# A change to a kernel

A Trainium2 kernel in raw Bass. Each change is traced through the code before it is run; then its result is given, and at the end why.

## The inputs

From the reference program:

~~~python
D_MODEL = 1024
BATCH = 1
SEQ = 128
DEPTH = 2
DEC_BATCH = 1
DEC_SEQ = 256
PAST_LEN = 128
GRID_W = 64
HEAD_DIM = 64
ATT_DIM = D_MODEL // 2
RWKV_DIM = D_MODEL // 4
CONV_DIM = D_MODEL // 4
MIX_DIM = ATT_DIM + RWKV_DIM + CONV_DIM
ATT_HEADS = ATT_DIM // HEAD_DIM
ATT_KV_HEADS = 2
ATT_GROUP = ATT_HEADS // ATT_KV_HEADS
KV_DIM = ATT_KV_HEADS * HEAD_DIM
WINDOW = 128
ATT_BLOCK = 128
ROPE_THETA = 10000.0
RWKV_HEADS = RWKV_DIM // HEAD_DIM
W_RANK = 32
A_RANK = 32
G_RANK = 64
RWKV_LNX_EPS = 64e-5
CONV_WIDTH = 3
CONV_GROUPS = CONV_DIM // HEAD_DIM
PEER_HEADS = 8
PEER_NKEYS = 128
PEER_EXPERTS = PEER_NKEYS * PEER_NKEYS
PEER_TOPK = 16
PEER_DKEY = 256
PEER_HALF = PEER_DKEY // 2
PEER_CHUNK = 128
LN_EPS = 1e-5
ALPHA = (2 * DEPTH) ** 0.25
BETA = (8 * DEPTH) ** -0.25
NEG = -1e30
IN_WIDTHS = (ATT_DIM, KV_DIM, KV_DIM,
             RWKV_DIM, RWKV_DIM, RWKV_DIM, 2 * W_RANK, 2 * A_RANK, G_RANK,
             CONV_DIM, CONV_DIM, CONV_DIM)
~~~

The reference program's inputs, by name, type and shape:

~~~text
x_prompt: float32 [1, 128, 1024]
x_sample: float32 [1, 256, 1024]
cache_k: float32 [1, 2, 128, 2, 64]
cache_v: float32 [1, 2, 128, 2, 64]
state_rwkv: float32 [1, 2, 2, 4, 64, 64]
c: float32 [1, 1024]
c_ctx: float32 [1024]
ln_in_g: float32 [1024]
ln_in_b: float32 [1024]
w_ada: float32 [2, 1024, 6144]
b_ada: float32 [2, 6144]
w_in: float32 [2, 1024, 2496]
w_out: float32 [2, 1024, 1024]
att_sink: float32 [2, 8]
rw_w0: float32 [2, 2, 256]
rw_w_up: float32 [2, 2, 32, 256]
rw_a0: float32 [2, 2, 256]
rw_a_up: float32 [2, 2, 32, 256]
rw_g_up: float32 [2, 64, 256]
rw_kk: float32 [2, 256]
rw_ka: float32 [2, 256]
rw_rk: float32 [2, 256]
rw_lnx_g: float32 [2, 256]
rw_lnx_b: float32 [2, 256]
conv_w: float32 [2, 3, 256]
ln1_g: float32 [2, 1024]
ln1_b: float32 [2, 1024]
ln2_g: float32 [2, 1024]
ln2_b: float32 [2, 1024]
peer_wq: float32 [2, 1024, 2048]
peer_subkeys: float32 [2, 8, 2, 128, 128]
peer_u: float32 [2, 16384, 1024]
peer_v: float32 [2, 16384, 1024]
~~~

## The kernel

This version passes the check below. Parts that the changes do not touch are left out, as marked.

~~~python
import numpy as np
import concourse.bass as bass
from concourse import mybir
from concourse.alu_op_type import AluOpType as ALU
from contextlib import ExitStack
ACT = mybir.ActivationFunctionType
AX = mybir.AxisListType
F32, F32R, BF16, U32 = mybir.dt.float32, mybir.dt.float32r, mybir.dt.bfloat16, mybir.dt.uint32
P = 128
D = 1024
KD = D // P
DEPTH = 2
TILES = 3
TOK = TILES * P
SEQ_OF_TILE = (0, 1, 1)
HD = 64
RANK = 32
CHUNK = 64
N_LEVELS = 6
HEADS = 8
N_IN = 20
# ... lines 22 to 25 left out
TOPK = 16
NK = 128
PH = 8
# ... lines 29 to 32 left out
N_ADA, N_PIN, N_POUT, N_PQ, N_PEXP = 24, 10, 4, 8, 128
# ... lines 34 to 50 left out
    def at(self, *name):
        i = self.n[name]
        return i % self.banks, i // self.banks
# ... lines 54 to 58 left out
def norm_steps(nc, dve, link, x, stats, mv, rstd, var_ready, std_ready, count, g, b, out):
    for h in range(2):
        ins = nc.vector.bn_stats(stats[:, 6 * h:6 * h + 6], x[:, 512 * h:512 * h + 512])
    link(ins)
    link(nc.vector.bn_aggr(mv, stats))
    nc.vector.tensor_scalar(mv[:, 1:2], mv[:, 1:2], LN_EPS, None, ALU.add).then_inc(var_ready, 1)
# ... lines 65 to 75 left out
def make_core(nc, ctx, dram):
    c = Core()
    c.nc, c.dram = nc, dram
    sb = lambda name, shape, dt=F32: ctx.enter_context(nc.sbuf_tensor(name, shape, dt))
    sem = lambda name: ctx.enter_context(nc.semaphore(name))
    c.ring = sb("ring", [P, SLOTS, PIECE])
    c.ident = sb("ident", [P, P])
# ... lines 83 to 110 left out
        ins = c.nc.tensor.matmul(out, c.silu[:, k, :], w[:, k, :], start=False, stop=(k == KD - 1))
    ins.then_inc(s.full[b], 1)
def ada_copy(c, s, act, rows, n):
    b, r = s.steps.at("ada", n)
    act.wait_ge(s.full[b], r + 1)
    c.nc.scalar.copy(rows[:, n * NW_ADA:(n + 1) * NW_ADA], s.bank[b][0:2, 0:NW_ADA]).then_inc(s.free[b], 1)
# ... lines 117 to 127 left out
def ada_columns(c, s, dve):
    b, r = s.steps.at("cols")
    dve.wait_ge(s.full[b], r + 1)
    cols = s.bank[b][:, 0:64].rearrange("p (q k s) -> p q k s", q=4, k=KD)
    c.nc.vector.tensor_copy(c.mod_cols[:, 0::2], cols[:, 0::2])
    c.nc.vector.tensor_scalar(c.mod_cols[:, 1::2], cols[:, 1::2], 1.0, None, ALU.add).then_inc(s.free[b], 1)
def store_gates(c, s, act, rows, place, stored):
# ... lines 135 to 137 left out
    for i, q in enumerate((2, 5)):
        act.dma_start(place[i], rows[:, q * D:(q + 1) * D]).then_inc(stored, 16)
    act.wait_ge(stored, 32)
def begin(c):
    nc, dram = c.nc, c.dram
    with ExitStack() as ctx:
        turns = [("ada", n) for n in range(N_ADA)] + [("cols",)]
# ... lines 145 to 149 left out
        S = s.named
        piece_full = [s.sem(f"piece_full{i}") for i in range(SLOTS)]
        x, gb, rows = s.sb("x", [P, TILES, D]), s.sb("gb", [P, 2, D]), s.sb("rows", [2, 6 * D])
        stats, mv, rstd = s.sb("stats", [P, TILES, 12]), s.sb("mv", [P, TILES, 2]), s.sb("rstd", [P, TILES])
        cond, cexp = s.sb("cond", [P, KD, 2]), s.sb("cond_exp", [P, KD, 2])
        with nc.Block() as block:
            @block.sync
            def _(sp):
                sp.dma_start(cond[:, :, :], dram["cond"]).then_inc(S["cond_in"], 16)
                sp.dma_start(rows[0:1, :], dram["b_ada"][0:1]).then_inc(S["bias_in"], 16)
# ... lines 160 to 168 left out
            def _(act):
                act.dma_start(c.ident[:, :], dram["ident"]).then_inc(S["gb_in"], 16)
# ... lines 171 to 175 left out
                nc.scalar.activation(cexp[:, :, :], cond[:, :, :], ACT.Exp, scale=-1.0).then_inc(S["exp_ready"], 1)
# ... lines 177 to 221 left out
class Stage:
    def __init__(self, c, ctx, name, turns, semaphores, banks=8):
        self.nc, self.ctx, self.name = c.nc, ctx, name
        self.steps = Turns(turns, banks)
        self.bank = [ctx.enter_context(c.nc.psum_tensor(f"{name}_bank{i}", [P, 512], F32)) for i in range(banks)]
        self.sems = []
        self.full = [self.sem(f"full{i}") for i in range(banks)]
        self.free = [self.sem(f"free{i}") for i in range(banks)]
        self.named = {n: self.sem(n) for n in semaphores}
    def sem(self, name):
        self.sems.append(self.ctx.enter_context(self.nc.semaphore(f"{self.name}_{name}")))
        return self.sems[-1]
    def sb(self, name, shape, dt=F32):
        return self.ctx.enter_context(self.nc.sbuf_tensor(f"{self.name}_{name}", shape, dt))
def in_order(eng, done):
    count = [0]
    def link(ins):
        count[0] += 1
        ins.then_inc(done, 1)
        eng.wait_ge(done, count[0])
    return link
def project(c, l, pT, att, rw):
    nc, dram = c.nc, c.dram
    turns = [("proj", b) for b in range(N_IN)]
    with ExitStack() as ctx:
        s = Stage(c, ctx, "project", turns, ["w_high", "w_low", "h_high", "h_low"])
        at, bank, full, free, S = s.steps.at, s.bank, s.full, s.free, s.named
        hs = s.sb("hs", [P, 2, KD, TOK], F32R)
        ws = s.sb("ws", [P, 2, 2, PIECE], F32R)
        with nc.Block() as block:
# ... lines 252 to 257 left out
            def _(act):
# ... lines 259 to 261 left out
                for m in range(N_PIN):
                    b, r = at("proj", 2 * m)
                    act.wait_ge(full[b], r + 1)
                    nc.scalar.copy(pT[:, 2 * m, :], bank[b][:, 0:TOK]).then_inc(free[b], 1)
# ... lines 266 to 285 left out
def split_high(c, s, act, first, m, ws, used=None):
# ... lines 287 to 291 left out
    c.nc.scalar.copy(ws[:, m % ws.shape[1], 0, :], c.ring[:, slot(n), :]).then_inc(s.named["w_high"], 1)
# ... lines 293 to 301 left out
def split_rows_high(c, s, act, source, hs, tiles=range(TILES)):
    for t in tiles:
        cols = slice(t * P, (t + 1) * P)
        c.nc.scalar.copy(hs[:, 0, :, cols], source[:, :, cols]).then_inc(s.named["h_high"], 1)
def split_rows_low(c, s, dve, source, hs, tiles=range(TILES)):
    for t in tiles:
        dve.wait_ge(s.named["h_high"], t + 1)
        cols = slice(t * P, (t + 1) * P)
# ... lines 310 to 345 left out
def attention_tables(c, ctx):
    sb = lambda name, shape: ctx.enter_context(c.nc.sbuf_tensor("att_" + name, shape, F32))
# ... lines 348 to 359 left out
def attention(c, l, pT, mixT, tables):
    nc, dram = c.nc, c.dram
    turns = [("rot", b) for b in range(5)] + [("avT",)]
    order = [("scores", 0)] + [part for t in range(1, TILES) for part in (("scores", t), ("values", t - 1))]
    order += [("values", TILES - 1)]
    for what, t in order:
# ... lines 366 to 371 left out
    with ExitStack() as ctx:
        s = Stage(c, ctx, "att", turns, ["k_out", "k_stored", "vdone", "pdone", "adone", "maxed", "expd",
                                         "sums", "scaled", "att_done", "conv_cols", "sink_exp"])
        at, bank, full, free, S = s.steps.at, s.bank, s.full, s.free, s.named
# ... lines 376 to 388 left out
        with nc.Block() as block:
# ... lines 390 to 411 left out
            def _(act):
                b, r = at("avT")
                act.wait_ge(full[b], r + 1)
                nc.scalar.copy(vkey[:, 1:4, :], bank[b][:, 0:TOK].rearrange("p (t n) -> p t n", t=TILES)).then_inc(free[b], 1)
                for what, t in order:
                    nk = 1 if t == 0 else 3
                    if what == "scores":
# ... lines 419 to 422 left out
                        nc.scalar.activation(row[:, t, 3, :], row[:, t, 3, :], ACT.Exp).then_inc(S["expd"], 1)
# ... lines 424 to 482 left out
            def _(pe):
# ... lines 484 to 496 left out
                for what, t in order:
                    if what == "scores":
                        for h in range(HEADS):
                            b, r = at("score", t, h)
                            pe.wait_ge(free[b], r)
                            rows = slice(HD * (h // 4), HD * (h // 4) + HD)
# ... lines 503 to 536 left out
def rwkv_tables(c, ctx):
    sb = lambda name, shape: ctx.enter_context(c.nc.sbuf_tensor("rwkv_" + name, shape, F32))
    a = Tables()
    a.cols, a.w_up, a.g_up = sb("cols", [P, N_COLS]), sb("w_up", [P, 2 * P]), sb("g_up", [HD, 2 * P])
# ... lines 541 to 544 left out
    for tensor, name in ((a.cols, "cols"), (a.w_up, "w_up"), (a.g_up, "g_up")):
# ... lines 546 to 550 left out
def rwkv(c, l, pT, mixT, tables):
    nc, dram = c.nc, c.dram
    turns = [("kk2", g) for g in range(2)]
# ... lines 554 to 579 left out
    with ExitStack() as ctx:
# ... lines 581 to 583 left out
        at, bank, full, free, S = s.steps.at, s.bank, s.full, s.free, s.named
        cols, w_up, g_up, headones = tables.cols, tables.w_up, tables.g_up, tables.headones
# ... lines 586 to 616 left out
        with nc.Block() as block:
            @block.sync
            def _(sp):
                sp.wait_ge(S["zeroed"], 1)
                for d in range(2):
                    for h in range(4):
                        rows = slice(HD * (h % 2), HD * (h % 2) + HD)
                        sp.dma_start(s_init[rows, d, h // 2, rows],
                                     dram["state_T"][bass.ds(l, 1), d, h].rearrange("a p n -> (a p) n")).then_inc(S["states_in"], 16)
                for d in range(2):
                    sp.wait_ge(S["state_out"], 2 * (d + 1))
                    for h in range(4):
                        rows = slice(HD * (h % 2), HD * (h % 2) + HD)
                        sp.dma_start(dram["new_state_T"][bass.ds(l, 1), d, h].rearrange("a p n -> (a p) n"),
                                     state_at(h // 2, 0, 2)[rows, rows]).then_inc(S["states"], 16)
# ... lines 632 to 637 left out
            def _(act):
# ... lines 639 to 645 left out
                for d in range(2):
                    for name, dst, col in (("decay", sig, C_W0), ("rate", rate, C_A0)):
                        for g in range(2):
                            b, r = at(name, d, g)
                            act.wait_ge(full[b], r + 1)
                            nc.scalar.activation(dst[d][:, g, :], bank[b][:, 0:TOK], ACT.Sigmoid,
                                                 bias=cols[:, col + 2 * d + g:col + 2 * d + g + 1]).then_inc(free[b], 1)
                for g in range(2):
                    b, r = at("gate", g)
                    act.wait_ge(full[b], r + 1)
                    nc.scalar.copy(gate[:, g, :], bank[b][:, 0:TOK]).then_inc(free[b], 1)
# ... lines 657 to 662 left out
                def exps(d):
# ... lines 664 to 668 left out
                    nc.scalar.activation(decayC[:, d], tot, ACT.Exp, scale=-DECAY).then_inc(S["adone"], 1)
                    act.wait_ge(S["adone"], d + 1)
                    nc.scalar.activation(t_inc, inc, ACT.Exp, scale=-DECAY).then_inc(S["exps"], 1)
                def tokens(d, g, t):
# ... lines 673 to 675 left out
                    for ch in range(2):
                        rows = slice(CHUNK * ch, CHUNK * ch + CHUNK)
# ... lines 678 to 681 left out
                for n, (g, t) in enumerate(GT):
                    tokens(0, g, t)
                    if n == 2:
                        exps(1)
                for d in range(2):
# ... lines 687 to 691 left out
                    for lev in range(1, N_LEVELS):
                        for g, hh in GH:
                            b, r = at("invY", d, lev, g, hh)
                            act.wait_ge(full[b], r + 1)
                            nc.scalar.copy(Ym[:, g, hh, :, :], bank[b][:, 0:TOK].rearrange("p (t n) -> p t n", t=TILES)).then_inc(free[b], 1)
                    for g, t in GT:
                        b, r = at("GW", d, g, t)
                        act.wait_ge(full[b], r + 1)
                        nc.scalar.copy(GW[:, g, t, :], bank[b][:, 0:2 * P]).then_inc(free[b], 1)
                    for g, t in GT:
                        b, r = at("H", d, g, t)
                        act.wait_ge(full[b], r + 1)
                        nc.scalar.copy(H[:, g, t, :], bank[b][:, 0:P]).then_inc(free[b], 1)
# ... lines 705 to 709 left out
            def _(dve):
                link = in_order(dve, S["vdone"])
                dve.wait_ge(c.rwkv_tables_in, 16 * 7)
                link(nc.vector.tensor_scalar(one_ka[:, :], cols[:, C_KA:C_KA + 2], -1.0, 1.0, ALU.mult, ALU.add))
                for g in range(2):
                    ins = nc.vector.tensor_scalar(kk[:, g, :], k_[:, g, :], cols[:, C_KK + g:C_KK + g + 1], None, ALU.mult)
# ... lines 716 to 722 left out
                link(nc.vector.reciprocal(t_exc, t_exc))
                link(nc.vector.tensor_tensor(kk[:, :, :], kk[:, :, :], t_exc, ALU.mult))
                flat = lambda ap: ap.rearrange("p g n -> p (g n)")
                def running_sums(d):
# ... lines 727 to 730 left out
                    link(nc.vector.tensor_tensor_scan(flat(Lsum[:, :, :]), resets[:, :], flat(sig[d]), 0.0, ALU.mult, ALU.add))
                    if d == 0:
                        nc.vector.tensor_tensor(t_exc, Lsum[:, :, :], sig[d], ALU.subtract).then_inc(S["exps_asked"], 1)
                    else:
                        by_chunk = flat(Lsum[:, :, :]).rearrange("p (k n) -> p k n", n=CHUNK)
                        tot = by_chunk[:, :, CHUNK - 1:CHUNK].to_broadcast([P, 2 * TOK // CHUNK, CHUNK])
                        link(nc.vector.tensor_tensor(flat(t_exc).rearrange("p (k n) -> p k n", n=CHUNK), tot, by_chunk, ALU.subtract))
                        nc.vector.tensor_tensor(t_inc, t_exc, sig[d], ALU.add).then_inc(S["exps_asked"], 1)
                def keys(d):
                    for g in range(2):
                        ins = nc.vector.tensor_scalar(kd[:, g, :], rate[d][:, g, :], cols[:, C_KA + g:C_KA + g + 1],
                                                      one_ka[:, g:g + 1], ALU.mult, ALU.add)
# ... lines 743 to 746 left out
                    else:
                        nc.vector.tensor_tensor(kdsum[:, :, :], kdsum[:, :, :], kd[:, :, :], ALU.add)
                    link(nc.vector.tensor_tensor(rate[d], rate[d], kk[:, :, :], ALU.mult))
                def operands(d):
                    dve.wait_ge(S["exps"], d + 1)
# ... lines 752 to 774 left out
                for d in range(2):
# ... lines 776 to 780 left out
                    def level(lev, g, hh):
                        lm = level_mask[:, d, lev, :].unsqueeze(1).to_broadcast([P, TILES, P])
# ... lines 783 to 785 left out
                    eye = c.ident[:, :].unsqueeze(1).to_broadcast([P, TILES, P])
# ... lines 787 to 789 left out
                    for g, hh in GH:
                        b, r = at("inv0", d, g, hh)
                        dve.wait_ge(full[b], r + 1)
                        nc.vector.tensor_tensor(DT[:, g, hh, :, :], Ak[:, g, hh, :, :], eye, ALU.add)
                        nc.vector.tensor_tensor(Dm[:, g, hh, :, :], bank[b][:, 0:TOK].rearrange("p (t n) -> p t n", t=TILES),
                                                eye, ALU.add).then_inc(free[b], 1)
# ... lines 796 to 799 left out
                    for lev in range(1, N_LEVELS):
                        for g, hh in GH:
                            for name, dst in (("invX", Dm), ("invXT", DT)):
# ... lines 803 to 806 left out
                                nc.vector.tensor_tensor(dst[:, g, hh, :, :], dst[:, g, hh, :, :],
                                                        bank[b][:, 0:TOK].rearrange("p (t n) -> p t n", t=TILES),
                                                        ALU.add).then_inc(free[b], 1)
                            if lev < N_LEVELS - 1:
                                level(lev + 1, g, hh)
                    for g, t in GT:
                        b, r = at("EF", d, g, t)
                        dve.wait_ge(full[b], r + 1)
                        ones2 = headones[:, :].unsqueeze(1).to_broadcast([P, 2, P])
                        eye2 = c.ident[:, :].unsqueeze(1).to_broadcast([P, 2, P])
                        link(nc.vector.tensor_tensor(ET[:, g, t, :, :], bank[b][:, 0:2 * P].rearrange("p (c n) -> p c n", c=2),
                                                     ones2, ALU.mult))
                        nc.vector.tensor_tensor(ET[:, g, t, :, :], ET[:, g, t, :, :], eye2, ALU.add)
# ... lines 820 to 824 left out
                    for g, t in GT:
                        b, r = at("QZ", d, g, t)
                        dve.wait_ge(full[b], r + 1)
                        nc.vector.tensor_tensor(QT[:, g, t, :], bank[b][:, 0:P], AR[d][:, g, 1, tile_cols(t)], ALU.add)
                        if d == 0:
                            ins = nc.vector.tensor_copy(y[:, g, tile_cols(t)], bank[b][:, P:2 * P])
                        else:
                            ins = nc.vector.tensor_tensor(y[:, g, tile_cols(t)], y[:, g, tile_cols(t)], bank[b][:, P:2 * P], ALU.add)
# ... lines 833 to 840 left out
                    for n, (s_, step) in enumerate(scans):
                        chunk = chunks[d, s_][step]
                        t, ch = divmod(chunk, 2)
                        for g in range(2):
                            b, r = at("scan", d, s_, step, g)
                            dve.wait_ge(full[b], r + 1)
                            ycols = slice(chunk * CHUNK, (chunk + 1) * CHUNK)
                            ins = None
                            if step < len(chunks[d, s_]) - 1 or s_ == 0:
                                ins = nc.vector.scalar_tensor_tensor(state_at(g, s_, step + 1), bank[b][:, CHUNK:CHUNK + P],
                                                                     decayC[:, d, g, chunk:chunk + 1], F_at(g, t, ch), ALU.mult, ALU.add)
                            if s_ == 0:
                                ins.then_inc(S["state_out"], 1)
                            nc.vector.tensor_tensor(y[:, g, ycols], y[:, g, ycols], bank[b][:, 0:CHUNK], ALU.add).then_inc(free[b], 1)
# ... lines 855 to 861 left out
                for g in range(2):
                    ins = nc.vector.scalar_tensor_tensor(t_inc[:, g, :], kdsum[:, g, :], cols[:, C_RK + g:C_RK + g + 1],
# ... lines 864 to 869 left out
                for g in range(2):
                    b, r = at("mean", g)
                    dve.wait_ge(full[b], r + 1)
                    nc.vector.scalar_tensor_tensor(y[:, g, :], bank[b][:, 0:TOK], -1.0 / HD, y[:, g, :], ALU.mult, ALU.add).then_inc(free[b], 1)
# ... lines 874 to 877 left out
                for g in range(2):
                    b, r = at("var", g)
                    dve.wait_ge(full[b], r + 1)
                    ins = nc.vector.tensor_scalar(t_exc[:, g, :], bank[b][:, 0:TOK], 1.0 / HD, LNX_EPS, ALU.mult, ALU.add)
                    ins.then_inc(free[b], 1)
                dve.wait_ge(S["var_root"], 1)
                link(nc.vector.reciprocal(t_exc, t_exc))
                link(nc.vector.tensor_tensor(y[:, :, :], y[:, :, :], t_exc, ALU.mult))
                for g in range(2):
                    ins = nc.vector.tensor_scalar(y[:, g, :], y[:, g, :], cols[:, C_LG + g:C_LG + g + 1],
                                                  cols[:, C_LB + g:C_LB + g + 1], ALU.mult, ALU.add)
                link(ins)
                link(nc.vector.tensor_tensor(y[:, :, :], y[:, :, :], t_inv, ALU.add))
# ... lines 891 to 895 left out
            def _(pe):
# ... lines 897 to 904 left out
                for d in range(2):
                    for name, base in (("decay", 0), ("rate", 2 * RANK)):
                        rows = slice(base + RANK * d, base + RANK * d + RANK)
                        for g in range(2):
                            b, r = at(name, d, g)
                            pe.wait_ge(free[b], r)
                            mm(bank[b][:, 0:TOK], w_up[rows, g * P:(g + 1) * P], pT[rows, WAB, :], start=True, stop=True).then_inc(full[b], 1)
# ... lines 912 to 915 left out
                for g in range(2):
                    b, r = at("vT", g)
                    pe.wait_ge(free[b], r)
                    for t in range(TILES):
                        ins = tr(bank[b][:, tile_cols(t)], v_[:, g, tile_cols(t)], c.ident[:, :])
# ... lines 921 to 923 left out
                def grams(d, g, t):
                    b, r = at("tokens", d, g, t)
                    pe.wait_ge(free[b], r)
                    for i, src in enumerate((AR[d][:, g, 0, tile_cols(t)], Bf[d][:, g, tile_cols(t)], Kf[d][:, g, tile_cols(t)])):
                        ins = tr(bank[b][:, tile_cols(i)], src, c.ident[:, :])
                    ins.then_inc(full[b], 1)
                    for hh in range(2):
                        b, r = at("gram", d, g, t, hh)
                        pe.wait_ge(free[b], r)
                        rows = slice(HD * hh, HD * hh + HD)
                        for i, src in enumerate((Bf[d], Kf[d])):
                            ins = mm(bank[b][:, 2 * i * P:2 * (i + 1) * P].rearrange("p (w n) -> p w n", w=2),
                                     src[rows, g, tile_cols(t)], AR[d][rows, g, :, tile_cols(t)], start=True, stop=True)
# ... lines 937 to 940 left out
                for d in range(2):
                    lv = lambda lev, g, hh: 4 * (d * N_LEVELS + lev) + 2 * g + hh + 1
                    for g, hh in GH:
# ... lines 944 to 946 left out
                        for t in range(TILES):
                            ins = tr(bank[b][:, tile_cols(t)], Ak[:, g, hh, t, :], c.ident[:, :])
# ... lines 949 to 1003 left out
                    for g, t in GT:
                        b, r = at("QZ", d, g, t)
                        pe.wait_ge(free[b], r)
                        for hh in range(2):
                            rows = slice(HD * hh, HD * hh + HD)
                            mm(bank[b][rows, 0:P], GW[:, g, t, rows], M[:, g, hh, t, 1, :], start=True, stop=True)
                        for hh in range(2):
                            rows = slice(HD * hh, HD * hh + HD)
                            mm(bank[b][rows, P:2 * P], H[:, g, t, rows], M[:, g, hh, t, 1, :], start=True, stop=False)
                            ins = mm(bank[b][rows, P:2 * P], v_tok[:, t, g * P + HD * hh:g * P + HD * hh + HD],
# ... lines 1014 to 1049 left out
def output(c, l, pT, mixT):
# ... lines 1051 to 1053 left out
    NW = PIECE // KD
    with ExitStack() as ctx:
        s = Stage(c, ctx, "output", parts, ["w_high", "w_low", "h_high", "h_low", "x_in", "vdone", "var_ready",
                                            "std_ready", "normed", "stored"])
        at, bank, full, free, S = s.steps.at, s.bank, s.full, s.free, s.named
# ... lines 1059 to 1062 left out
        with nc.Block() as block:
# ... lines 1064 to 1085 left out
            def _(dve):
# ... lines 1087 to 1093 left out
                for t in range(TILES):
                    for n in range(N_POUT):
# ... lines 1096 to 1098 left out
                        cols = slice(n * NW, (n + 1) * NW)
                        dve.wait_ge(full[b], r + 1)
                        nc.vector.tensor_tensor(part[:, t, cols], bank[b][:, 0:NW], gates[:, SEQ_OF_TILE[t], cols], ALU.mult).then_inc(free[b], 1)
# ... lines 1102 to 1104 left out
                    link(nc.vector.scalar_tensor_tensor(x[:, t, :], x[:, t, :], ALPHA, part[:, t, :], ALU.mult, ALU.add))
# ... lines 1106 to 1141 left out
    x, gates, gb = views
    for t in range(TILES):
        eng.dma_start(x[:, t, :], c.x_dram[t]).then_inc(loaded, 16)
    for i in range(2):
        gate = c.gate_dram[bass.ds(l, 1), which, i]
        eng.dma_start(gates[:, i, :], gate.rearrange("a n -> (a n)").partition_broadcast(P)).then_inc(loaded, 16)
    for i in range(2):
        eng.dma_start(gb[:, i, :], layer_row(c.dram[name], l)[i].partition_broadcast(P)).then_inc(loaded, 16)
SHORT = 4
LONG_ROWS = SHORT * TOPK
CAND = LONG_ROWS + (TOPK - SHORT) * SHORT
def routing(c, l, xs, route):
    nc, dram = c.nc, c.dram
# ... lines 1155 to 1164 stand in the diff
        hT, rows_mod = c.hT, s.sb("rows_mod", [2, 6 * D])
        ws = s.sb("ws", [P, 2, 2, PIECE], F32R)
        qT, keys, sc = s.sb("qT", [P, HP, TOK]), s.sb("keys", [P, HP, NK]), s.sb("sc", [P, HP, TILES, NK])
        top, idx = s.sb("top", [P, HP, TOPK]), s.sb("idx", [P, HP, TOPK], U32)
        spares, used = hT[:, :, :].rearrange("p k n -> p (k n)"), [0]
        def spare(n):
            used[0] += n
            return spares[:, used[0] - n:used[0]]
        cand = spare(PH * CAND).rearrange("p (h n) -> p h n", h=PH)
        best, pos = s.sb("best", [P, PH, TOPK]), s.sb("pos", [P, PH, TOPK], U32)
        shifted = s.sb("shifted", [P, 2, PH * TOPK], U32)
        place = spare(2 * PH * TOPK).rearrange("p (w k) -> p w k", w=2)
        posf, start = spare(PH * TOPK), spare(PH * TOPK)
        iota16 = s.sb("iota16", [P, TOPK])
        pick = s.sb("pick", [P, 2, PH * TOPK, TOPK])
        chosen = spare(3 * PH * TOPK).rearrange("p (w k) -> p w k", w=3)
        rows = s.sb("rows", [P, 2, PH])
        rest, gT = spare(TOK), spare(TOK)
        idxf = [spare(HP * TOPK).rearrange("p (h k) -> p h k", h=HP) for _ in range(2)]
        def picks(w):
            return pick[:, w, :, :].rearrange("p (h k) a -> p h k a", h=PH)
        def tables(t, w):
            found = idxf[t % 2].rearrange("p (h two) k -> p h two k", two=2)[:, :, w, :]
            return found.unsqueeze(2).to_broadcast([P, PH, TOPK, TOPK])
        with nc.Block() as block:
            @block.gpsimd
            def _(pool):
                link = in_order(pool, S["pdone"])
                for t in range(TILES):
# ... lines 1194 to 1197 left out
                    for w in range(2):
                        link(nc.gpsimd.tensor_tensor(picks(w), picks(w), tables(t, w), ALU.mult))
                        n = TOPK // 2
                        while n > 1:
                            link(nc.gpsimd.tensor_tensor(pick[:, w, :, 0:n], pick[:, w, :, 0:n], pick[:, w, :, n:2 * n], ALU.add))
                            n //= 2
                        if t > 0:
                            b, r = at("route", t - 1)
                            pool.wait_ge(full[b], r + 1)
                        ins = nc.gpsimd.tensor_tensor(chosen[:, w, :].unsqueeze(2), pick[:, w, :, 0:1], pick[:, w, :, 1:2], ALU.add)
                    ins.then_inc(S["indexed"], 1)
            @block.sync
            def _(sp):
                refill(c, s, sp, l, AT_Q, N_PQ)
                for n in range(AT_ADA + SLOTS, AT_EXP + SLOTS):
                    b, r = at("ada", n - SLOTS - AT_ADA)
# ... lines 1214 to 1216 left out
            def _(act):
                act.dma_start(rows_mod[0:1, :], dram["b_ada"][NEXT:NEXT + 1]).then_inc(S["bias_in"], 16)
                act.dma_start(keys[:, :, :], layer_row(dram["subkeys_T"], l)).then_inc(S["keys_in"], 16)
                act.dma_start(iota16[:, :], dram["iota16"]).then_inc(S["keys_in"], 16)
                split_high(c, s, act, AT_Q, 0, ws)
                split_rows_high(c, s, act, hT, xs)
                split_high(c, s, act, AT_Q, 1, ws)
                for n in range(HP):
                    b, r = at("q", n)
                    act.wait_ge(full[b], r + 1)
                    nc.scalar.copy(qT[:, n, :], bank[b][:, 0:TOK]).then_inc(free[b], 1)
                    if n % 2 == 1 and n // 2 + 2 < N_PQ:
                        split_high(c, s, act, AT_Q, n // 2 + 2, ws, at("q", n))
                for t in range(TILES):
                    for n in range(HP // 4):
# ... lines 1232 to 1247 stand in the diff
                link = in_order(dve, S["vdone"])
                V = nc.vector
                split_low(c, s, dve, AT_Q, 0, ws)
# ... lines 1251 to 1256 stand in the diff
                    for n in range(HP // 4):
                        b, r = at("sc", t, n)
                        dve.wait_ge(free[b], r + 1)
                    for r8 in range(2):
                        part = slice(8 * r8, 8 * r8 + 8)
                        for n in range(HP):
                            ins = V.max(top[:, n, part], sc[:, n, t, :])
                        link(ins)
                        for n in range(HP):
                            ins = V.max_index(idx[:, n, part], top[:, n, part], sc[:, n, t, :])
# ... lines 1267 to 1272 stand in the diff
                    half0, half1, long = tops[:, :, 0, :], tops[:, :, 1, :], [P, PH, SHORT, TOPK]
                    V.tensor_tensor(cand[:, :, 0:LONG_ROWS].rearrange("p h (a b) -> p h a b", a=SHORT),
                                    half0[:, :, 0:SHORT].unsqueeze(3).to_broadcast(long),
                                    half1.unsqueeze(2).to_broadcast(long), ALU.add)
                    short = [P, PH, TOPK - SHORT, SHORT]
                    ins = V.tensor_tensor(cand[:, :, LONG_ROWS:CAND].rearrange("p h (a b) -> p h a b", b=SHORT),
                                          half0[:, :, SHORT:TOPK].unsqueeze(3).to_broadcast(short),
                                          half1[:, :, 0:SHORT].unsqueeze(2).to_broadcast(short), ALU.add)
                    link(ins)
                    for r8 in range(2):
                        part = slice(8 * r8, 8 * r8 + 8)
                        for h in range(PH):
                            ins = V.max(best[:, h, part], cand[:, h, :])
                        link(ins)
                        for h in range(PH):
                            ins = V.max_index(pos[:, h, part], best[:, h, part], cand[:, h, :])
                        if r8 == 0:
                            for h in range(PH):
                                ins = V.match_replace(cand[:, h, :], best[:, h, part], cand[:, h, :], NEG)
                        link(ins)
                    flat = pos[:, :, :].rearrange("p h k -> p (h k)")
                    V.tensor_copy(posf[:, :], flat)
                    V.tensor_scalar(shifted[:, 0, :], flat, 4, None, ALU.logical_shift_right)
                    link(V.tensor_scalar(shifted[:, 1, :], flat, 2, None, ALU.logical_shift_right))
                    link(V.tensor_copy(place[:, :, :], shifted[:, :, :]))
                    link(V.scalar_tensor_tensor(place[:, 0, :], place[:, 1, :], float(LONG_ROWS // SHORT - SHORT), place[:, 0, :],
                                                ALU.subtract, ALU.max))
                    link(V.tensor_scalar(start[:, :], place[:, 0, :], float(SHORT), float(LONG_ROWS - SHORT * SHORT), ALU.mult, ALU.add))
                    link(V.scalar_tensor_tensor(start[:, :], place[:, 0, :], float(TOPK), start[:, :], ALU.mult, ALU.min))
                    if t > 0:
                        b, r = at("route", t - 1)
                        dve.wait_ge(full[b], r + 1)
                    link(V.tensor_tensor(place[:, 1, :], posf[:, :], start[:, :], ALU.subtract))
                    numbers = iota16[:, :].unsqueeze(1).to_broadcast([P, PH * TOPK, TOPK])
                    if t > 0:
                        dve.wait_ge(S["indexed"], t)
                    for w in range(2):
                        ins = V.tensor_tensor(pick[:, w, :, :], place[:, w, :].unsqueeze(2).to_broadcast([P, PH * TOPK, TOPK]),
                                              numbers, ALU.is_equal)
                        if w == (0 if t == TILES - 1 else 1):
                            ins.then_inc(S["counted"], 1)
                    if t == TILES - 1:
                        link(ins)
                        link(V.tensor_tensor(picks(1), picks(1), tables(t, 1), ALU.mult))
# ... lines 1317 to 1329 stand in the diff
                link(V.tensor_copy(route[:, 2, :], gT[:, :]))
                link(V.tensor_tensor(rest[:, :], gT[:, :], route[:, 2, :], ALU.subtract))
                link(V.tensor_copy(route[:, 3, :], rest[:, :]))
                V.tensor_tensor(route[:, 4, :], rest[:, :], route[:, 3, :], ALU.subtract)
                ada_columns(c, s, dve)
            @block.tensor
            def _(pe):
                pe.wait_ge(S["h_low"], TILES)
                for n in range(HP):
                    weight_blocks_times_h(c, s, pe, n, at("q", n), ws, xs)
                pe.wait_ge(S["keys_in"], 32)
                for n in range(HP):
                    b, r = at("q", n)
                    pe.wait_ge(free[b], r + 1)
                for t in range(TILES):
                    for n in range(HP // 4):
                        b, r = at("sc", t, n)
                        pe.wait_ge(free[b], r)
                        for i in range(4):
                            ins = nc.tensor.matmul(bank[b][:, i * P:(i + 1) * P], qT[:, 4 * n + i, t * P:(t + 1) * P],
# ... lines 1350 to 1367 stand in the diff
    nc, dram = c.nc, c.dram
    STEPS = NK
    BT = TOK // JG
    UN = 4
    with ExitStack() as ctx:
        sem = lambda name: ctx.enter_context(nc.semaphore("exp_" + name))
        sb = lambda name, shape, dt=F32: ctx.enter_context(nc.sbuf_tensor("exp_" + name, shape, dt))
        Us, Vs = sb("Us", [P, 2, 2, D], F32R), sb("Vs", [P, 2, D], F32R)
        spare = c.hT[:, :, :].rearrange("p k n -> p (k n)")
        gel, wa = spare[:, 0:TOK], spare[:, TOK:2 * TOK]
        Ai = spare[:, 2 * TOK:2 * TOK + BT * NK].bitcast(BF16).rearrange("p (b t n) -> p b t n", b=2, t=BT)
        was = sb("was", [P, 2, 2, TOK], F32R)
        Bj = sb("Bj", [P, 2, 4, BT, JG], BF16)
        iota = sb("iota", [P, NK + JG], BF16)
# ... lines 1382 to 1406 left out
        with nc.Block() as block:
# ... lines 1408 to 1420 left out
            def _(pool):
                nc.gpsimd.memset(was[:, 1, :, :].bitcast(F32), 0.0).then_inc(zeroed, 1)
                nc.gpsimd.memset(Vs[:, :, :].bitcast(F32), 0.0).then_inc(zeroed, 1)
                def scale_one_hot(m, it8, u):
                    tok = it8 * (UN * BT) + u * BT
                    pool.wait_ge(bj_hot, m + 1)
                    for i in range(3):
                        ins = nc.gpsimd.tensor_tensor(Bj[:, u % 2, 1 + i, :, :], Bj[:, u % 2, 0, :, :],
                                                      route[:, 2 + i, bass.ds(tok, BT)].unsqueeze(2).to_broadcast([P, BT, JG]), ALU.mult)
# ... lines 1430 to 1434 left out
                def step(it, it8, chunk, u, j, last):
# ... lines 1436 to 1438 left out
                    for h in range(2):
                        cols = slice(512 * h, 512 * h + 512)
                        pool.wait_ge(v_hi, 2 * j + (h + 1))
                        nc.gpsimd.tensor_tensor(Vs[:, 1, cols], part_of(q, u)[:, cols], Vs[:, 0, cols].bitcast(F32),
# ... lines 1443 to 1445 left out
            def _(act):
                def step(it, it8, chunk, u, j, last):
# ... lines 1448 to 1453 left out
                    nc.scalar.copy(was[:, u % 2, 0, :], wa[:, :]).then_inc(wa_hi, 1)
                    q = V_PIECE[u // 2]
                    act.wait_ge(c.ring_full[at_slot(q)], have(q, it))
                    for h in range(2):
                        cols = slice(512 * h, 512 * h + 512)
                        act.wait_ge(acc_done, 2 * j + (h + 2))
                        nc.scalar.copy(Vs[:, 0, cols], part_of(q, u)[:, cols]).then_inc(v_hi, 1)
                act.sem_inc(gelu_done, 1)
                with act.Fori(0, JG // UN) as it8:
                    for u in range(UN):
                        act.wait_ge(w_done, it8 * UN + (u + 3))
                        nc.scalar.copy(W[:, 0, bass.ds(it8 * (UN * BT) + u * BT, BT), :],
# ... lines 1466 to 1468 left out
            def _(dve):
                V = nc.vector
                def build_one_hot(m, it8, u, base):
                    tok = it8 * (UN * BT) + u * BT
                    numbers = iota[:, bass.ds(base, JG)].unsqueeze(1).to_broadcast([P, BT, JG])
                    dve.wait_ge(w_done, m + 1)
                    V.tensor_tensor(Bj[:, u % 2, 0, :, :], numbers,
                                    route[:, 1, bass.ds(tok, BT)].unsqueeze(2).to_broadcast([P, BT, JG]),
                                    ALU.is_equal).then_inc(bj_hot, 1)
                    for n in range(BT):
                        ins = V.tensor_scalar(Ai[:, u % 2, n, :], iota[:, 0:NK], route[:, 0, bass.ds(tok + n, 1)], None, ALU.is_equal)
                    ins.then_inc(ai_ready, 1)
                def store_w(m, it8, u, buf):
                    tok = it8 * (UN * BT) + u * BT
                    dve.wait_ge(w_done, m + 3)
                    V.tensor_copy(W[:, buf, bass.ds(tok, BT), :],
# ... lines 1485 to 1491 left out
                def split_u(it, u, j):
# ... lines 1493 to 1495 left out
                    V.tensor_copy(Us[:, u % 2, 0, :], part_of(q, u)).then_inc(u_hi, 1)
                    dve.wait_ge(u_hi, j + 1)
                    V.tensor_tensor(Us[:, u % 2, 1, :], part_of(q, u), Us[:, u % 2, 0, :].bitcast(F32),
                                    ALU.subtract).then_inc(u_lo, 1)
                def step(it, it8, chunk, u, j, last):
                    if chunk < CHUNKS - 1:
                        build_one_hot(j + JG, it8, u, (chunk + 1) * JG)
                    elif not last:
# ... lines 1504 to 1507 left out
                    V.tensor_tensor(wa[:, :], gel[:, :], W[:, chunk % 2, :, bass.ds(it8 * UN + u, 1)].rearrange("p t a -> p (t a)"),
                                    ALU.mult).then_inc(wa_done, 1)
                    dve.wait_ge(wa_hi, j + 1)
                    V.tensor_tensor(was[:, u % 2, 1, :], wa[:, :], was[:, u % 2, 0, :].bitcast(F32), ALU.subtract).then_inc(wa_lo, 1)
# ... lines 1512 to 1517 left out
            def _(pe):
# ... lines 1519 to 1528 left out
                def add_v(buf, first=False, last=False):
                    for h in range(2):
                        cols = slice(512 * h, 512 * h + 512)
                        for t in range(TILES):
                            tok = slice(t * P, (t + 1) * P)
                            for n, (a, v) in enumerate(((0, 0), (0, 1), (1, 0))):
                                ins = mm(acc[2 * t + h][:, :], was[:, buf, a, tok], Vs[:, v, cols],
# ... lines 1536 to 1564 left out
def finish(c, l, acc, late):
    nc, dram = c.nc, c.dram
    turns = [turn for t in range(TILES) for turn in feature_turns(t)]
    with ExitStack() as ctx:
        s = Stage(c, ctx, "finish", turns, ["vdone", "var_ready", "std_ready", "normed", "stored"], banks=2)
        S = s.named
# ... lines 1571 to 1573 left out
        with nc.Block() as block:
# ... lines 1575 to 1590 left out
            def _(dve):
                link = in_order(dve, S["vdone"])
                dve.wait_ge(x_in, 16 * LOADS_FOR_NORM)
                for t in range(TILES):
                    for h in range(2):
                        cols = slice(512 * h, 512 * h + 512)
                        ins = nc.vector.tensor_tensor(part[:, t, cols], acc[2 * t + h][:, :], gates[:, SEQ_OF_TILE[t], cols], ALU.mult)
                    link(ins)
                    link(nc.vector.scalar_tensor_tensor(x[:, t, :], x[:, t, :], ALPHA, part[:, t, :], ALU.mult, ALU.add))
# ... lines 1600 to 1610 left out
def build(nc, dram):
    with ExitStack() as ctx:
        c = make_core(nc, ctx, dram)
        begin(c)
        with nc.Fori(0, DEPTH) as l:
# ... lines 1616 to 1625 left out
            with ExitStack() as mid:
                xs = mid.enter_context(nc.sbuf_tensor("xs", [P, 2, KD, TOK], F32R))
                route = mid.enter_context(nc.sbuf_tensor("route", [P, 5, TOK], BF16))
                routing(c, l, xs, route)
# ... lines 1630 to 1632 left out
                experts(c, l, xs, route, acc, W, late)
                finish(c, l, acc, late)
def shape_constants():
# ... lines 1636 to 1641 left out
    for axis, pos in enumerate((t // HD, t % HD)):
# ... lines 1643 to 1647 left out
        for axis in range(2):
# ... lines 1649 to 1659 left out
        before = (s_ < t_) if d == 0 else (s_ > t_)
# ... lines 1661 to 1666 left out
    return {
        "ident": np.eye(P, dtype=f), "cosT": np.tile(cosT, (2, 1)), "sinT": np.tile(sinT, (2, 1)), "rotate": rot,
        "att_mask": mask, "gram_mask": gram.reshape(P, 2, 4 * P), "level_mask": level,
        "headones": (s_ // HD == t_ // HD).astype(f), "resets": resets,
        "iota16": np.tile(np.arange(TOPK, dtype=f), (P, 1)),
    }
def lay_out(i):
# ... lines 1674 to 1687 left out
    out = {
# ... lines 1689 to 1700 left out
        "cols": cat([halves(i[n]) for n in ("rw_w0", "rw_a0", "rw_kk", "rw_ka", "rw_rk", "rw_lnx_g", "rw_lnx_b")]
# ... lines 1702 to 1706 left out
        "subkeys_T": tile(i["peer_subkeys"].reshape(L, 2 * PH, NK, P).transpose(0, 3, 1, 2)),
# ... lines 1708 to 1726 left out
~~~

## The check

Each version is built for the chip and then run in the instruction-level simulator with its race detector on. The run must end, and the outputs must be finite and agree with the reference within bounds. A version can fail by a data race, a semaphore race, a deadlock, NaN or inf, wrong values, a read of memory that it has not written, or a refusal by the build. The simulator fills memory that was never written with NaN and refuses most reads of bytes that still belong to an earlier tile.

## Change 1, to the kernel above

~~~diff
--- before.py
+++ after.py
@@ -1155,10 +1155,13 @@
     HP = 2 * PH
     turns = [("q", n) for n in range(HP)]
     turns += [("sc", t, n) for t in range(TILES) for n in range(HP // 4)]
-    PART = (10, 20, N_ADA)
-    for t in range(TILES):
-        turns += [("ada", n) for n in range(PART[t - 1] if t else 0, PART[t])] + [("route", t)]
-    turns += [("cols",)]
+    work = []
+    for n in range(N_ADA):
+        work.append(("ada", n))
+        work += [("exps", t) for t in range(TILES - 1) if n + 1 == (7, 14)[t]]
+        work += [("route", t) for t in range(TILES - 1) if n + 1 == (12, 19)[t]]
+    work += [("exps", TILES - 1), ("route", TILES - 1)]
+    turns += [item for item in work if item[0] != "exps"] + [("cols",)]
     with ExitStack() as ctx:
         s = Stage(c, ctx, "route", turns, ["w_high", "w_low", "h_high", "h_low", "counted", "multiplied", "indexed", "pdone", "bias_in", "gates_stored", "keys_in", "vdone", "normed", "exp_asked", "exps", "routed", "split"])
         at, bank, full, free, S = s.steps.at, s.bank, s.full, s.free, s.named
@@ -1232,16 +1235,18 @@
                         b, r = at("sc", t, n)
                         act.wait_ge(full[b], r + 1)
                         nc.scalar.copy(sc[:, 4 * n:4 * n + 4, t, :], bank[b][:, :].rearrange("p (h n) -> p h n", h=4)).then_inc(free[b], 1)
-                for t in range(TILES):
-                    for n in range(PART[t - 1] if t else 0, PART[t]):
+                for what, n in work:
+                    if what == "ada":
                         ada_copy(c, s, act, rows_mod, n)
-                    act.wait_ge(S["exp_asked"], t + 1)
-                    nc.scalar.activation(chosen[:, 2, :], chosen[:, 2, :], ACT.Exp).then_inc(S["exps"], 1)
-                    b, r = at("route", t)
-                    act.wait_ge(full[b], r + 1)
-                    cols = slice(t * P, (t + 1) * P)
-                    nc.scalar.copy(route[:, 0:2, cols], bank[b][:, 0:2 * P].rearrange("p (w n) -> p w n", w=2))
-                    nc.scalar.copy(gT[:, cols], bank[b][:, 2 * P:3 * P]).then_inc(free[b], 1)
+                    elif what == "exps":
+                        act.wait_ge(S["exp_asked"], n + 1)
+                        nc.scalar.activation(chosen[:, 2, :], chosen[:, 2, :], ACT.Exp).then_inc(S["exps"], 1)
+                    else:
+                        b, r = at("route", n)
+                        act.wait_ge(full[b], r + 1)
+                        cols = slice(n * P, (n + 1) * P)
+                        nc.scalar.copy(route[:, 0:2, cols], bank[b][:, 0:2 * P].rearrange("p (w n) -> p w n", w=2))
+                        nc.scalar.copy(gT[:, cols], bank[b][:, 2 * P:3 * P]).then_inc(free[b], 1)
                 store_gates(c, s, act, rows_mod, c.gate_dram[bass.ds(l + 1, 1)].rearrange("a i s n -> (a i) s n"), S["gates_stored"])
             @block.vector
             def _(dve):
@@ -1251,6 +1256,12 @@
                 split_rows_low(c, s, dve, hT, xs)
                 for m in range(1, N_PQ):
                     split_low(c, s, dve, AT_Q, m, ws)
+                c3 = chosen[:, 2, :].rearrange("p (h k) -> p h k", h=PH)
+                def softmax_rest(t):
+                    dve.wait_ge(S["exps"], t + 1)
+                    link(V.tensor_reduce(rows[:, 0, :], c3, AX.X, ALU.add))
+                    link(V.reciprocal(rows[:, 1, :], rows[:, 0, :]))
+                    V.tensor_tensor(c3, c3, rows[:, 1, :].unsqueeze(2).to_broadcast([P, PH, TOPK]), ALU.mult).then_inc(S["routed"], 1)
                 dve.wait_ge(S["keys_in"], 32)
                 dve.wait_ge(S["h_low"], TILES)
                 for t in range(TILES):
@@ -1267,6 +1278,8 @@
                         if r8 == 0:
                             for n in range(HP):
                                 ins = V.match_replace(sc[:, n, t, :], top[:, n, part], sc[:, n, t, :], NEG)
+                            if t > 0:
+                                softmax_rest(t - 1)
                         link(ins)
                     V.tensor_copy(idxf[t % 2], idx[:, :, :])
                     tops = top[:, :, :].rearrange("p (h two) k -> p h two k", two=2)
@@ -1317,13 +1330,9 @@
                         V.tensor_reduce(chosen[:, 1, :], pick[:, 1, :, :], AX.X, ALU.add)
                         dve.wait_ge(S["multiplied"], 1)
                         V.tensor_reduce(chosen[:, 0, :], pick[:, 0, :, :], AX.X, ALU.add)
-                    c3 = chosen[:, 2, :].rearrange("p (h k) -> p h k", h=PH)
                     V.tensor_tensor(c3, best[:, :, :], best[:, :, 0:1].to_broadcast([P, PH, TOPK]),
                                     ALU.subtract).then_inc(S["exp_asked"], 1)
-                    dve.wait_ge(S["exps"], t + 1)
-                    link(V.tensor_reduce(rows[:, 0, :], c3, AX.X, ALU.add))
-                    link(V.reciprocal(rows[:, 1, :], rows[:, 0, :]))
-                    V.tensor_tensor(c3, c3, rows[:, 1, :].unsqueeze(2).to_broadcast([P, PH, TOPK]), ALU.mult).then_inc(S["routed"], 1)
+                softmax_rest(TILES - 1)
                 for t in range(TILES):
                     b, r = at("route", t)
                     dve.wait_ge(free[b], r + 1)
@@ -1350,18 +1359,19 @@
                                                    keys[:, 4 * n + i, :], start=True, stop=True)
                         ins.then_inc(full[b], 1)
                 pe.wait_ge(S["bias_in"], 16)
-                for t in range(TILES):
-                    for n in range(PART[t - 1] if t else 0, PART[t]):
+                for what, n in work:
+                    if what == "ada":
                         m = AT_ADA + n
                         ada_product(c, s, pe, rows_mod, c.ring_full[slot(m)], filled(m), slot(m), n)
-                    b, r = at("route", t)
-                    pe.wait_ge(S["routed"], t + 1)
-                    if t < TILES - 1:
-                        pe.wait_ge(S["indexed"], t + 1)
-                    pe.wait_ge(free[b], r)
-                    for w in range(3):
-                        ins = nc.tensor.transpose(bank[b][:, w * P:(w + 1) * P], chosen[:, w, :], c.ident[:, :])
-                    ins.then_inc(full[b], 1)
+                    elif what == "route":
+                        b, r = at("route", n)
+                        pe.wait_ge(S["routed"], n + 1)
+                        if n < TILES - 1:
+                            pe.wait_ge(S["indexed"], n + 1)
+                        pe.wait_ge(free[b], r)
+                        for w in range(3):
+                            ins = nc.tensor.transpose(bank[b][:, w * P:(w + 1) * P], chosen[:, w, :], c.ident[:, :])
+                        ins.then_inc(full[b], 1)
                 ada_transposes(c, s, pe, rows_mod)
         clear(nc, s.sems)
 def experts(c, l, xs, route, acc, W, late):
~~~

### Trace

1. The diff, hunk by hunk.
 - Turns: `PART` becomes a `work` list with "ada", "exps" and "route" items. "exps" is dropped from `turns`, and the bank numbering of some ada and route turns moves.
 - ACT: walks `work`. The Exp on `chosen[:, 2, :]` is parted from the copy of the route bank (`exp_asked`, `exps`, `full`, `free`).
 - DVE: a new `softmax_rest(t)` touches `exps`, `rows`, `c3`, `vdone` (through `link`) and `routed`.
 - DVE, `r8 == 0` branch: calls `softmax_rest(t - 1)` between the `match_replace` loop and `link(ins)`.
 - DVE tail: the old in-loop softmax goes. `softmax_rest(TILES - 1)` follows the loop.
 - PE: walks `work`, ignoring "exps".

2. The list by hand. ada 0..6, exps 0, ada 7..11, route 0, ada 12..13, exps 1, ada 14..18, route 1, ada 19..23, exps 2, route 2. Turns before it: 16 "q" and 12 "sc", so ada 0 is turn 28. Without exps, route 0 is turn 28+12 = 40 (bank 0, round 5), route 1 is 28+19+1 = 48 (bank 0, round 6), and route 2 is 28+24+2 = 54 (bank 6, round 6). "cols" is turn 55, bank 7. PE issues in exactly this order and ACT evacuates in the same order, so each bank's `full` and `free` count up round by round. The sync queue uses `at("ada", n - SLOTS - AT_ADA)`, which follows the new numbering by name.

3. Can the new order deadlock? ACT stands at exps 0 after ada 6 until `exp_asked` is 1, which DVE gives at the end of trip 0. Nothing printed in trip 0 needs an ada bank or a route. ACT then raises `exps` to 1. DVE in trip 1 meets `dve.wait_ge(S["exps"], 1)`, passes, and raises `routed` to 1. PE at route 0 needs `routed >= 1` and `indexed >= 1`; Pool's trip 0 depends on `counted`, raised in DVE's trip 0. Only later in trip 1 does DVE wait on route 0's `full`. Trip 2 repeats this with exps 1 and route 1. After the loop, exps 2 is asked, `softmax_rest(2)` raises `routed` to 3, and PE does route 2 without `indexed`. While ACT stalls at exps, PE may run ahead by up to eight banks and then waits on `free`, but nothing ACT needs lies behind that. No cycle.

4. Does trip t overwrite `c3` while PE still transposes tile t-1? The new subtract into `c3` in trip 1 lies below `dve.wait_ge(full[b], r + 1)` for `("route", t - 1)`, whose increment sits on the third transpose. That wait closes it. Pool's write of `chosen[:, w, :]` has its own wait on the same bank for t > 0. ACT's Exp of trip 1 waits for `exp_asked` 2, later still. Ordered.

5. Does Exp finish before DVE reads? `softmax_rest` waits on `exps >= t + 1`, incremented by the activation itself. The `rows` buffer is used only there in the printed lines, and calls are one trip apart.

6. Neighbours of the added call on DVE. The sequence in trip 1, `r8 == 0`, is:
 `ins = V.match_replace(sc[:, n, t, :], ...)` for n = 0..15,
 then `softmax_rest(0)`,
 then `link(ins)`.
 `softmax_rest` returns nothing and does not rebind `ins`, so `link(ins)` still names the sixteenth `match_replace`, issued before the softmax. And `link` does `count[0] += 1; ins.then_inc(done, 1); eng.wait_ge(done, count[0])`. So the increment of `vdone` is attached to an instruction in front of those of `softmax_rest`, while its count is taken after theirs. Question: do the waits inside still mean what they meant?

7. Numbers. Let `vdone` stand at k, and `count[0]` be k, after the previous link (the one following the sixteen `V.max`, which was waited for). Program order as emitted:
 - match_replace n = 15, increments to k+1 when done;
 - wait `exps >= 1`;
 - `tensor_reduce(rows[:, 0, :])`, the link takes count k+1;
 - wait `vdone >= k+1`;
 - `reciprocal(rows[:, 1, :], rows[:, 0, :])`, the link takes count k+2;
 - wait `vdone >= k+2`;
 - `tensor_tensor(c3, c3, rows[:, 1, :] ...)`, increments `routed`;
 - wait `vdone >= k+3` from `link(ins)`.
 Three increments exist: match_replace, reduce, reciprocal. On a strict FIFO they land in that order. The wait for k+1 is therefore met by match_replace alone, and `reciprocal` may begin while `tensor_reduce` is still writing `rows[:, 0, :]`. The wait for k+2 is met by the reduce, so the multiply may read `rows[:, 1, :]` before the reciprocal has written it.

8. Does something else order the pair? Both are on VectorE. The Trainium skill's VectorE page says the pipeline drain does not make a same-engine read after write safe, and names a small statistic of `tensor_reduce` read stale by the next instruction's scalar operand. The only other wait in `softmax_rest` is on `exps`, ahead of the reduce. So the reduce to reciprocal dependency and the reciprocal to multiply dependency both lack an ordering, on every schedule, in trips 1 and 2.

9. Could this instead be reported as a semaphore race? All three increments come from one FIFO engine, and `h_high` in `split_rows_high` is likewise raised several times by one engine without waits between. The counts are deterministic and total k+3, so no wait hangs either. The fault is in the memory accesses on `rows`.

10. The remaining places. After the final `softmax_rest(TILES - 1)` there is no held `ins`; its links run k+1, k+2 in the right order and are sound. `link(ins)` in trip 1 waits k+3, which covers `match_replace` before the next `V.max` of `sc`. In trip 0 the call is skipped and the link is as before. Operands are SBUF on VectorE with the same shapes as the removed lines, so no rule of operands is met anew. Lines between the hunks in the left-out parts are not judged.

11. Weighing. Deadlock, bank reuse and the reuse of `chosen` close. The late `link(ins)` shifts the increments of `vdone` by one against the waits in `softmax_rest(0)`, leaving the read of `rows[:, 0, :]` by `reciprocal` unordered with its write, first in trip 1 of the first layer. Wrong values could follow only if the run went on. The forecast is a data race on `rows`.

Verdict before the run: it fails with a data race (chance of passing: 5 in 100).

### Result

The version failed with a data race.

~~~text
RaceCondition: Single-core race (core 0)
READ(route_rows) without proper synchronization with prior op WRITE(route_rows) which is DVE instruction #729, but this READ is only synchronized with DVE instructions through #728.
Prior Instruction I-5374 : DVE TensorReduce wait:S[route_exps]>=1 out=[dt.float32@route_rows_set:[[16, 128], [1, 8]]] in=[dt.float32@hT_set+1664:[[3072, 128], [16, 8], [1, 16]]] op=AluOpType.add axis=AxisListType.X  update:S[route_vdone]++1
Current Instruction I-5376 : DVE Reciprocal wait:S[route_vdone]>=17 out=[dt.float32@route_rows_set+8:[[16, 128], [1, 8]]] in=[dt.float32@route_rows_set:[[16, 128], [1, 8]]]  update:S[route_vdone]++1
~~~

## Trying a fix

Step 7 found this. DVE #729 is the TensorReduce writing `route_rows`; Reciprocal's `route_vdone >= 17` reaches only #728, the held `match_replace`. The repair must attach that increment and its wait before `softmax_rest` starts linking. The final call holds no instruction and needs no mending.

~~~diff
--- before.py
+++ after.py
@@ -1279,7 +1279,7 @@
                             for n in range(HP):
                                 ins = V.match_replace(sc[:, n, t, :], top[:, n, part], sc[:, n, t, :], NEG)
-                            if t > 0:
-                                softmax_rest(t - 1)
                         link(ins)
+                        if r8 == 0 and t > 0:
+                            softmax_rest(t - 1)
                     V.tensor_copy(idxf[t % 2], idx[:, :, :])
                     tops = top[:, :, :].rearrange("p (h two) k -> p h two k", two=2)
~~~

The sixteenth `match_replace` now takes its count and is waited for first, so the reduce and the reciprocal each raise the count their reader awaits. The total of `vdone` is unchanged, and no buffer grows. The multiply still raises `routed` before DVE waits for the route bank, so no cycle appears. The remaining risk is a fault in the new `work` order or a left-out line that the first race hid; the printed bank counts speak against it. Chance of passing: 93 in 100.

The patched version passed the check.

The pass confirms that the reported race is gone and that the `work` order builds and ends in the simulator; the patched version was not run on a chip. The patch cures the fault: increments and counts now follow one order. The reduce now waits for the last `match_replace`, where before only its reader waited. The word "must" above was too strong: calling `softmax_rest` in front of the `match_replace` loop would also keep increments and counts in one order. The new call site and the rest of the change stay.

## Why change 1 failed

The deciding rule comes from the code of `in_order` and the Trainium skill's VectorE page: a same-engine read after write on VectorE with no explicit drain between needs a semaphore, and a count guards it only when the count cannot be reached before the producer has finished. Before change 1 the same three lines stood with no older `ins` pending.

A chip may be exposed too: that page measured a following instruction reading the tail of a just-written tile stale, the last 32 or so bf16 columns. `rows[:, 0, :]` is eight fp32 columns; this case is not run on a chip.

The trace in hindsight. Steps 6 and 7 decided the case, by taking `ins` and the counts by hand; the printed links give k = 16 in trip 1.

Step 3 is false in "run ahead by up to eight banks": at exps 0 ACT has copied ada 6, and PE can do only ada 7..11, five turns, before route 0 waits on `routed`; exps 1 likewise leaves ada 14..18, five. The same step says that exps 2 is asked after the loop; the subtract that raises `exp_asked` to 3 is the last line of trip 2, inside the loop, and `softmax_rest(TILES - 1)` follows it. The step's conclusion is unaffected. The same step's dependence of Pool on `counted` rests on left-out lines.

The second pair, multiply after reciprocal, follows from the code but the message does not name it; the patched version does not have it. The result settles the doubt in step 9: the checker named memory, not the semaphore.

To carry over. When a call that does its own counted links is moved between an instruction and that instruction's deferred `link(ins)`, list increments in queue order and counts in call order, and check that no wait can be met before the producer that it guards has finished. An increment on a later compute instruction of the same in-order queue serves as well as one on the producer itself.
